# A change to a kernel

A Trainium2 kernel in raw Bass. Each change is traced through the code before it is run; then its result is given, and at the end why.

## The inputs

From the reference program:

~~~python
D_MODEL = 1024
BATCH = 1
SEQ = 256
DEPTH = 1
DEC_BATCH = 8
DEC_SEQ = 4
PAST_LEN = 2048
PAGE_SIZE = 128
GDN_HEADS = 8
GDN_DK = 128
GDN_DV = 128
GDN_CONV = 4
GDN_CHUNK = 64
QK_W = GDN_HEADS * GDN_DK
V_W = GDN_HEADS * GDN_DV
QKV_W = 2 * QK_W + V_W
CONF_DIM = D_MODEL
CONF_WIDTH = 31
MEM_LEN = 256
XA_HEADS = 4
XA_DH = D_MODEL // XA_HEADS
N_EXPERTS = 32
TOP_K = 4
D_FF = D_MODEL
SWIGLU_ALPHA = 1.702
SWIGLU_LIMIT = 7.0
SPLITS = (QKV_W, QKV_W + V_W, QKV_W + V_W + GDN_HEADS, QKV_W + V_W + 2 * GDN_HEADS,
          QKV_W + V_W + 2 * GDN_HEADS + 2 * CONF_DIM)
N_IN = SPLITS[-1] + 2 * D_MODEL
kernel_name = "hybrid_gdn_conformer_memxattn_moe_step"
~~~

The reference program's inputs, by name, type and shape:

~~~text
x_prompt: float32 [1, 256, 1024]
x_sample: float32 [8, 4, 1024]
mem_prompt: float32 [1, 256, 1024]
state_gdn: float32 [1, 8, 8, 128, 128]
state_gdn_conv: float32 [1, 8, 3, 3072]
state_conf_conv: float32 [1, 8, 30, 1024]
cache_mem_k: float32 [1, 8, 256, 4, 256]
cache_mem_v: float32 [1, 8, 256, 4, 256]
norm_mix: float32 [1, 1024]
w_in: float32 [1, 1024, 8208]
gdn_conv_w: float32 [1, 4, 3072]
gdn_a_log: float32 [1, 8]
gdn_dt_bias: float32 [1, 8]
gdn_norm: float32 [1, 128]
gdn_o: float32 [1, 1024, 1024]
conf_conv_w: float32 [1, 31, 1024]
conf_conv_b: float32 [1, 1024]
conf_ln_g: float32 [1, 1024]
conf_ln_b: float32 [1, 1024]
conf_pw2: float32 [1, 1024, 1024]
conf_pw2_b: float32 [1, 1024]
w_out: float32 [1, 1024, 1024]
norm_xa: float32 [1, 1024]
norm_mem: float32 [1, 1024]
xa_q: float32 [1, 1024, 1024]
xa_kv: float32 [1, 1024, 2048]
xa_o: float32 [1, 1024, 1024]
norm_ffn: float32 [1, 1024]
router_w: float32 [1, 1024, 32]
router_b: float32 [1, 32]
moe_w1: float32 [1, 32, 1024, 2048]
moe_b1: float32 [1, 32, 2048]
moe_w2: float32 [1, 32, 1024, 1024]
moe_b2: float32 [1, 32, 1024]
norm_final: float32 [1024]
~~~

## The kernel

This version passes the check below. Parts that the changes do not touch are left out, as marked.

~~~python
from contextlib import ExitStack
import concourse.bass as bass
from concourse import mybir
F32 = mybir.dt.float32
I32 = mybir.dt.int32
BF16 = mybir.dt.bfloat16
ALU = mybir.AluOpType
ACT = mybir.ActivationFunctionType
AX = mybir.AxisListType.X
P = 128
D = 1024
KC = D // P
SEQ, NB, DT = 256, 8, 4
NS = NB * DT
T = SEQ + NS
TT = (T + P - 1) // P
TROWS = [P, P, NS]
H = 8
GC = 4
QC = 3 * H
GM = GC - 1
GLEN = GM + SEQ + NB * (GM + DT)
CW = 31
CM = CW - 1
CLEN = CM + SEQ + NB * (CM + DT)
# ... lines 26 to 34 left out
def build(nc, d):
    with ExitStack() as ctx:
        def sb(name, shape, dt=F32):
            return ctx.enter_context(nc.sbuf_tensor(name, shape, dt))
        def sem(name):
            return ctx.enter_context(nc.semaphore(name))
        bank = [ctx.enter_context(nc.psum_tensor(f"bank{i}", [P, 512], F32)) for i in range(8)]
        ident = sb("ident", [P, P])
        ones = sb("ones", [P, P])
        level_mask = sb("level_mask", [P, LEVELS, P])
# ... lines 45 to 50 stand in the diff
        prm = sb("prm", [P, NPT * P])
        abias = sb("abias", [P, 2, H])
        rbias = sb("rbias", [P, E])
        w_ab = sb("w_ab", [P, KC, 2 * H])
        w_router = sb("w_router", [P, KC, E])
        ring = sb("ring", [P, RING, 2048])
        xT = sb("xT", [P, KC, T])
        hT = sb("hT", [P, KC, T])
        arena = sb("arena", [P, 19200])
        SC = sb("SC", [P, 3, T])
        sg = sb("sg", [P, 2, T])
        rounds = sb("rounds", [1, 2, E], I32)
        A_QKV, A_Z = 0, QC * GLEN
        A_CV = A_Z + KC * T
        A_SA = A_CV + KC * CLEN
        A_SB = A_SA + KC * T
        assert A_SB + KC * T <= 19200
        def at(off, *shape):
            n = 1
            for s in shape:
                n *= s
            v = arena[:, off:off + n]
            if len(shape) == 2:
                return v.rearrange("p (a b) -> p a b", a=shape[0])
            if len(shape) == 3:
                return v.rearrange("p (a b c) -> p a b c", a=shape[0], b=shape[1])
            return v
        qkv = at(A_QKV, QC, GLEN)
        zs = at(A_Z, KC, T)
        cvx = at(A_CV, KC, CLEN)
        gate_a = at(A_SA, KC, T)
        gate_b = at(A_SB, KC, T)
# ... lines 83 to 93 left out
        def vec(name, k):
            return prm[:, VEC[name] + k:VEC[name] + k + 1]
# ... lines 96 to 129 left out
        w_here = [sem(f"w_here{i}") for i in range(RING)]
        w_free = sem("w_free")
        ld_x, ld_par, ld_conf, ld_gdn, ld_small = [sem(f"ld_{n}") for n in ("x", "par", "conf", "gdn", "small")]
        ld_mem, ld_state, masks_made, pads_made, tr_done, proj_done = [
            sem(n) for n in ["ld_mem", "ld_state", "masks_made", "pads_made", "tr_done", "proj_done"]]
        sq_made, sq_used, root_in, root_made, norm_made, act_self = [
            sem(n) for n in ["sq_made", "sq_used", "root_in", "root_made", "norm_made", "act_self"]]
        dve_self, pool_self, sig_made, acc_made, ab_done, ab_dve = [
            sem(n) for n in ["dve_self", "pool_self", "sig_made", "acc_made", "ab_done", "ab_dve"]]
        ab_act, g_pe, g_dve, g_act, g_pool, st_out = [
            sem(n) for n in ["ab_act", "g_pe", "g_dve", "g_act", "g_pool", "st_out"]]
        stores, conf_tail_made, gdn_tail_made, conf_s_made, conf_made, conv_made = [
            sem(n) for n in ["stores", "conf_tail_made", "gdn_tail_made", "conf_s_made", "conf_made", "conv_made"]]
        mean_done, mean_read, centred, scaled, silu_made, st_conf_rows = [
            sem(n) for n in ["mean_done", "mean_read", "centred", "scaled", "silu_made", "st_conf_rows"]]
        st_gdn_rows, l2_read, l2_root, gl_made, banks_clear, gc_done = [
            sem(n) for n in ["st_gdn_rows", "l2_read", "l2_root", "gl_made", "banks_clear", "gc_done"]]
        gc_read, unit_made, o_made, scores_done, max_made, exp_made = [
            sem(n) for n in ["gc_read", "unit_made", "o_made", "scores_done", "max_made", "exp_made"]]
        probs_made, pt_done, pt_made, xo_done, xo_made, s_scores = [
            sem(n) for n in ["probs_made", "pt_done", "pt_made", "xo_done", "xo_made", "s_scores"]]
        sT_made, v_used, logits_done, chosen_made, counts_done, rounds_made = [
            sem(n) for n in ["sT_made", "v_used", "logits_done", "chosen_made", "counts_done", "rounds_made"]]
        p_made, pg_made, xg_done, xg_evac, gate_made, sigm_made = [
            sem(n) for n in ["p_made", "pg_made", "xg_done", "xg_evac", "gate_made", "sigm_made"]]
        act_made, ysb_made, yt_done, ytok_evac, cg_done, cg_evac = [
            sem(n) for n in ["act_made", "ysb_made", "yt_done", "ytok_evac", "cg_done", "cg_evac"]]
        scat_done, scat_add, ex_self, ex_pe, ex_dve, ex_actv = [
            sem(n) for n in ["scat_done", "scat_add", "ex_self", "ex_pe", "ex_dve", "ex_actv"]]
        lo_made, hi_made, gates_made, gates_T_done, gates_T_made, b2_done = [
            sem(n) for n in ["lo_made", "hi_made", "gates_made", "gates_T_done", "gates_T_made", "b2_done"]]
        b2_added, ld_b2, xlo_evac, yhi_evac, ylo_made, cgl_made = [
            sem(n) for n in ["b2_added", "ld_b2", "xlo_evac", "yhi_evac", "ylo_made", "cgl_made"]]
# ... lines 163 to 168 stand in the diff
            n = {}
            def link(ins, signal=None, value=None, wait=True, lag=0):
                to = s if signal is None else signal
                n[to.name] = n.get(to.name, 0) + 1
                ins.then_inc(to, 1)
                if wait:
# ... lines 175 to 186 left out
        gdn_hist = qkv[:, :, GM + SEQ:GLEN].rearrange("p c (b s) -> p c b s", s=GM + DT)
# ... lines 188 to 198 left out
        gdn_tail = at(A_SA + QC * P, QC, GM + NB * GM)
# ... lines 200 to 210 left out
        J_GLU, J_QKV, J_Z, J_GATE, J_PW2, J_O, J_OUT, J_KV, J_XQ, J_XO = 0, 16, 40, 48, 64, 72, 80, 88, 96, 104
        NP_GLU, NP_QKV, NP_Z, NP_GATE, NP_PW2, NP_O, NP_OUT = 0, 8, 20, 24, 32, 36, 40
        NP_KV, NP_XQ, NP_CACHE, NP_XO = 44, 52, 56, 72
        def job_ready(eng, j):
            eng.wait_ge(proj_done, j + 1)
        def job_left(eng, j):
            eng.wait_ge(proj_free[j % 4], j // 4 + 1)
        def proj_bank(j):
            return bank[j % 4][:, 0:T]
        def s4(ap):
            return ap.rearrange("p (b s) -> p b s", s=DT)
        def conf_new(c):
            return conf_hist[:, c, :, CM:CM + DT]
        hflat = hT[:, :, :].rearrange("p k t -> p (k t)")
        w3 = TT * P
        G = {}
        for n, name in enumerate(["decay", "mt", "pt", "x", "y", "ct0"]):
# ... lines 228 to 233 stand in the diff
            G[name] = at(A_CV + n * w3, TT, P)
        states = at(A_CV + 8 * w3, NB, P)
        rest = at(A_CV + 8 * w3 + NB * P, 368)
        assert 8 * w3 + NB * P + 368 <= KC * CLEN
# ... lines 238 to 240 left out
        vn_s = rest[0:NS, 160:288]
        k_last = rest[0:NS, 288:289]
        k_last_p = rest[0:NS, 292:324]
        s_one, vn0, vn1 = sg[:, 0, 0:P], sg[:, 0, P:2 * P], sg[:, 1, 0:P]
        s_fin = sg[:, 1, P:2 * P]
        small = at(A_SB + KC * T, 264)
        def small3(i):
            return small[:, i:i + 24].rearrange("p (t n) -> p t n", t=TT)
# ... lines 249 to 256 stand in the diff
                n *= x
            v = arena[:, off:off + (n + 1) // 2].bitcast(BF16)[:, 0:n]
            if len(shape) == 2:
# ... lines 260 to 264 left out
        mem_rows = at(0, 2, D)
# ... lines 266 to 290 left out
        ex_y_hi, ex_y_lo = half(9280, D)[0:CAP], half(9792, D)[0:CAP]
        ex_cg_hi, ex_cg_lo = half(10304, T)[0:CAP], half(10448, T)[0:CAP]
        ex_onehot, ex_pg = half(10592, TT, CAP), at(10688, TT, CAP)
        b2_rows = at(10880, D)[0:E]
        gates_T = at(11904, T)[0:E]
        w_lo = [half(12544 + 1024 * i, 2 * D) for i in range(6)] + [
# ... lines 297 to 304 stand in the diff
        XP, XD, XA = 4 + KC, 18 + KC, 4
        def at_least(eng, s, v):
            if not isinstance(v, int) or v > 0:
# ... lines 308 to 348 left out
        def _(sp):
            for n, src in enumerate(pieces):
# ... lines 351 to 359 left out
                sp.dma_start(dst.rearrange("p (k n) -> p k n", k=src.shape[1]), src).then_inc(w_here[n % RING], 16)
# ... lines 361 to 376 left out
        def _(pool):
# ... lines 378 to 395 left out
            own(pool.tensor_tensor(causal[0:NS, 1, 0:NS], level_mask[0:NS, 0, 0:NS], level_mask[0:NS, 1, 0:NS], ALU.add))
            own(pool.tensor_tensor(causal[0:NS, 1, 0:NS], causal[0:NS, 1, 0:NS], ident[0:NS, 0:NS], ALU.add))
            own(pool.memset(batch_of[:, :], 1.0))
            own(pool.affine_select(out=batch_of[:, :], in_=batch_of[:, :], compare_op=ALU.is_ge, fill=0.0,
                                   base=0, pattern=[[-DT, NB]], channel_multiplier=1))
            own(pool.affine_select(out=batch_of[:, :], in_=batch_of[:, :], compare_op=ALU.is_ge, fill=0.0,
                                   base=DT - 1, pattern=[[DT, NB]], channel_multiplier=-1))
            own(pool.memset(last_of[:, :], 0.0))
# ... lines 404 to 409 stand in the diff
            pool.wait_ge(tr_free[1], 3)
            own(pool.memset(qkv[:, :, 0:GM], 0.0), pads_made)
            pool.wait_ge(conf_tail_made, KC)
            for j in range(CW):
# ... lines 414 to 421 left out
                for lo, hi, c0 in wj:
                    w = prm[:, c0:c0 + hi - lo].unsqueeze(2).unsqueeze(3).to_broadcast((P, hi - lo, NB, DT))
                    x = conf_hist[:, lo:hi, :, j:j + DT]
                    out = conf_acc if j == 0 else conf_tmp
                    last = own(pool.tensor_tensor(out[:, lo:hi], x, w, ALU.mult))
                if j:
# ... lines 428 to 433 stand in the diff
                own(pool.tensor_copy(gl_wide, gl[:, :, h:h + 1].to_broadcast((P, TT, P))))
# ... lines 435 to 441 stand in the diff
                step(pool, g_dve, DVE_STEPS, h, "xt0")
                for l in range(1, LEVELS):
                    if l >= 3:
# ... lines 445 to 447 left out
                    m = level_mask[:, l:l + 1, :].to_broadcast((P, n, P))
                    own(pool.tensor_tensor(ct[:, 0:n, :], G["mt"][:, 0:n, :], m, ALU.mult), g_pool)
                step(pool, g_pe, PE_STEPS, h, "sample")
                own(pool.tensor_tensor(states, states, G["eg"][:, 2, DT - 1:NS:DT].unsqueeze(2).to_broadcast((P, NB, P)),
# ... lines 452 to 462 left out
        def _(pe):
# ... lines 464 to 476 left out
            sq = [0]
            def sum_squares(b, n=KC, cols_=T, lag=0):
                for k in range(n):
                    pe.wait_ge(sq_made, sq[0] + 1)
                    mm(bank[b][:, 0:cols_], ones[:, :], SC[:, sq[0] % 2, 0:cols_],
                       start=(k == 0), stop=(k == n - 1)).then_inc(sq_used, 1)
                    sq[0] += 1
            def piece(n):
                pe.wait_ge(w_here[n % RING], 16 * (n // RING + 1))
            def project(job, n0, pieces_, rhs):
                for p_ in range(pieces_):
                    piece(n0 + p_)
                    w = dense(n0 + p_)
                    for half in range(2):
                        j = job + 2 * p_ + half
                        if j >= 4:
                            job_left(pe, j - 4)
                        for k in range(KC):
                            last = mm(proj_bank(j), w[:, k, P * half:P * (half + 1)], rhs(k),
                                      start=(k == 0), stop=(k == KC - 1))
                        last.then_inc(proj_done, 1)
            pe.wait_ge(masks_made, 1)
# ... lines 499 to 504 left out
            sum_squares(6)
            pe.wait_ge(norm_made, 1)
            x = lambda k: hT[:, k, :]
            project(J_GLU, NP_GLU, 8, x)
            project(J_QKV, NP_QKV, 2, x)
            pe.wait_ge(conf_tail_made, KC)
# ... lines 511 to 519 stand in the diff
            pe.wait_ge(tr_free[0], 15)
            pe.wait_ge(tr_free[1], 15)
            for t in range(TT):
                for k in range(KC):
# ... lines 524 to 545 stand in the diff
                last = mm(bank[7][:, 8 * t:8 * t + 8], causal[:, t // 2, :], gl[:, t, :], start=True, stop=True)
            last.then_inc(gc_done, 1)
            def tiles(b, lhsT, rhs, n=TT, small=True):
                for t in range(n):
                    r = P if t < 2 or not small else NS
                    last = mm(bank[b][0:r, P * t:P * t + r], lhsT(t), rhs(t), start=True, stop=True)
                return last
            r_ = lambda t: P if t < 2 else NS
# ... lines 554 to 570 left out
            for h in range(H):
# ... lines 572 to 577 left out
                for l in range(1, LEVELS):
# ... lines 579 to 603 left out
                    if l == 5:
                        D_("vnT")
                        tp(bank[5][0:NS, P:2 * P], vnT_s, ident[:, :]).then_inc(g_pe, 1)
# ... lines 607 to 639 left out
                mm(bank[6][:, P:2 * P], vn1, G["pt"][:, 1, :], start=False, stop=True)
                mm(bank[6][:, 2 * P:2 * P + NS], vn_s, G["pt"][0:NS, 2, 0:NS], start=True, stop=True)
                mm(bank[7][:, 3 * P:4 * P], G["kd"][:, 1, :], vn1, start=True, stop=True).then_inc(g_pe, 1)
                D_("states")
# ... lines 644 to 650 stand in the diff
            project(J_OUT, NP_OUT, 4, lambda k: gate_a[:, k, :])
            pe.wait_ge(ld_mem, 16)
            for t in range(2):
                for half in range(2):
                    turn([(mem_rows[:, t, P * (4 * half + i):P * (4 * half + i + 1)], P) for i in range(4)])
            sum_squares(7, KC, ML)
            pe.wait_ge(norm_made, 3)
            sum_squares(6)
# ... lines 659 to 672 left out
            pe.wait_ge(norm_made, 4)
# ... lines 674 to 756 left out
            pe.wait_ge(norm_made, 5)
# ... lines 758 to 826 left out
            def scatter(c, y, g_, signal):
# ... lines 828 to 831 left out
                mm(out, y[1][:, f_], g_[0], start=False, stop=True).then_inc(signal, 1)
# ... lines 833 to 894 left out
            pe.wait_ge(norm_made, 6)
# ... lines 896 to 899 left out
        def _(act):
            own = chain(act, act_self)
            A = nc.scalar.activation
            sq, root = [0], [0]
            def squares(src, n=KC, cols_=T):
                for k in range(n):
                    if sq[0] >= 2:
                        act.wait_ge(sq_used, sq[0] - 1)
                    A(SC[:, sq[0] % 2, 0:cols_], src(k), ACT.Square).then_inc(sq_made, 1)
                    sq[0] += 1
            def take_root(cols_=T):
                root[0] += 1
                act.wait_ge(root_in, root[0])
                A(SC[:, 2, 0:cols_], SC[:, 2, 0:cols_], ACT.Sqrt).then_inc(root_made, 1)
            def sigmoid(n, src, **kw):
                if n >= 2:
                    act.wait_ge(*sg_reader[n - 2])
                A(sg[:, n % 2, :], src, ACT.Sigmoid, **kw).then_inc(sig_made, 1)
            def read_bank(n, dst, shape, rows=P, w=512):
                act.wait_ge(tr_done, n + 1)
                A(dst, view(4 + n % 2, rows, w, shape), ACT.Copy).then_inc(tr_free[n % 2], 1)
            act.dma_start(st_x[:, 0:2, :], d["x_prompt"][0].rearrange("(t p) n -> p t n", p=P)).then_inc(ld_x, 16)
            act.dma_start(st_x[0:NS, 2, :], d["x_sample"].rearrange("b s n -> (b s) n")).then_inc(ld_x, 16)
# ... lines 923 to 937 left out
            act.dma_start(st_gdn[0:NB * GM, :], d["state_gdn_conv"][0].rearrange("b s n -> (b s) n")).then_inc(ld_gdn, 16)
# ... lines 939 to 941 left out
            act.dma_start(rbias[:, :], d["router_b"].to_broadcast((P, E))).then_inc(ld_small, 16)
            act.dma_start(abias[:, 0, :], d["gdn_dt_bias"].to_broadcast((P, H))).then_inc(ld_small, 16)
            act.dma_start(abias[:, 1, :], d["gdn_a_log"].to_broadcast((P, H))).then_inc(ld_small, 16)
            act.dma_start(d["out_conf_s"][0][:, 0:CM - DT, :], d["state_conf_conv"][0][:, DT:CM, :]).then_inc(stores, 16)
            act.wait_ge(tr_free[0], 3)
            act.wait_ge(tr_free[1], 3)
            squares(lambda k: xT[:, k, :])
            take_root()
            for c in range(KC):
                j = J_GLU + 4 * (c // 2) + 2 + c % 2
                job_ready(act, j)
                sigmoid(c, proj_bank(j))
            def q_raw(c):
                j = J_QKV + c
                job_ready(act, j)
                if c == 0:
# ... lines 958 to 964 stand in the diff
                own(A(conf_rows[0:CM + NS, 512 * i:512 * i + 512], bank_rows(act, N_IN_JOBS + i, CM + NS), ACT.Copy),
                    tr_free[(N_IN_JOBS + i) % 2], (N_IN_JOBS + i) // 2 + 1)
            act.dma_start(d["out_conf_p"][0, 0], conf_rows[0:CM, :]).then_inc(st_conf_rows, 16)
            for b in range(NB):
                act.dma_start(d["out_conf_s"][0, b, CM - DT:CM, :],
# ... lines 970 to 1016 stand in the diff
                D_ = lambda name: step(act, g_dve, DVE_STEPS, h, name)
                P_ = lambda name: step(act, g_pe, PE_STEPS, h, name)
                flat = lambda n_: G[n_].rearrange("p a b -> p (a b)")
# ... lines 1020 to 1026 left out
                A(flat("x"), bank[6][:, 0:w3], ACT.Copy).then_inc(g_act, 1)
                for l in range(1, LEVELS):
                    for c in "ab":
                        t_ = chain_tiles(c, l)
                        P_(f"y{c}{l}")
                        A(flat("y")[:, P * t_[0]:P * (t_[-1] + 1)], bank[Y_BANK[c]][:, P * t_[0]:P * (t_[-1] + 1)],
                          ACT.Copy).then_inc(g_act, 1)
                    if l == 2:
                        P_("w_s")
                        A(flat("nwt")[:, SEQ:T], bank[5][:, 3 * P:3 * P + NS], ACT.Copy, scale=-1.0).then_inc(g_act, 1)
                    if l == 4:
                        P_("sample")
                        A(w_q_s.rearrange("p b i s -> p (b i s)"), bank[4][:, 0:64], ACT.Copy).then_inc(g_act, 1)
                P_("w")
                A(flat("nwt")[:, P:2 * P], bank[6][:, 3 * P:4 * P], ACT.Copy, scale=-1.0).then_inc(g_act, 1)
# ... lines 1042 to 1048 stand in the diff
            act.wait_ge(tr_free[1], 17)
            squares(lambda k: memT[:, k, :], KC, ML)
            take_root(ML)
            for j in range(J_OUT + 4, J_OUT + 8):
                job_left(act, j)
            squares(lambda k: xT[:, k, :])
            take_root()
# ... lines 1056 to 1066 left out
            for c in range(KC):
                j = J_XQ + c
                job_ready(act, j)
                A(xq[:, c, :], proj_bank(j), ACT.Copy).then_inc(proj_free[j % 4], 1)
            sc = XC ** -0.5 * P ** -0.5
            for u in range(2 * XH + 1):
# ... lines 1073 to 1078 left out
                if u:
# ... lines 1080 to 1082 left out
                    A(xo[:, XC * h:XC * h + XC, P * t:P * (t + 1)],
                      bank[4 + v % 2][:, ML:2 * ML].rearrange("p (c n) -> p c n", c=XC), ACT.Copy).then_inc(xo_made, 1)
# ... lines 1085 to 1091 left out
            A(probs[:, 0, :], bank[6][:, 0:ML], ACT.Copy).then_inc(sT_made, 1)
# ... lines 1093 to 1098 left out
            A(xo[:, :, SEQ:T], bank[5][:, 0:KC * NS].rearrange("p (c n) -> p c n", c=KC), ACT.Copy).then_inc(xo_made, 1)
# ... lines 1100 to 1109 left out
            def extra(e, first):
                n, r0 = load_rounds(act, e)
                with act.If(n > 0):
                    with act.Fori(0, n) as j:
                        r = act.snap(r0 + j)
                        act.wait_ge(ex_pe, r * XP + XPE["gather"])
                        A(flat3(ex_xg_lo), bank[3][:, 0:KC * CAP], ACT.Copy).then_inc(ex_actv, 1)
                        act.wait_ge(ex_dve, r * XD + XDVE["gate"])
                        A(sig_, gate_, ACT.Sigmoid, scale=1.702).then_inc(ex_actv, 1)
                        act.wait_ge(ex_pe, r * XP + XPE["gates"])
                        A(ex_cg_hi, bank[5][0:CAP, 0:T], ACT.Copy).then_inc(ex_actv, 1)
# ... lines 1121 to 1130 left out
            def gates_in(e):
                act.wait_ge(cg_done, e)
                A(cg_hi, bank[5][0:CAP, 0:T], ACT.Copy).then_inc(cg_evac, 1)
            def expert(e, first, last_one):
# ... lines 1135 to 1138 left out
                A(sig_, gate_, ACT.Sigmoid, scale=1.702).then_inc(sigm_made, 1)
                if not last_one:
                    act.wait_ge(xg_done, e + 2)
                    A(flat3(xg_lo), bank[3][:, 0:KC * CAP], ACT.Copy).then_inc(xlo_evac, 1)
            act.wait_ge(rounds_made, 1)
            act.wait_ge(xg_done, 1)
            A(flat3(xg_lo), bank[3][:, 0:KC * CAP], ACT.Copy).then_inc(xlo_evac, 1)
# ... lines 1146 to 1158 left out
            for i in (1, 3, 5):
                r = TROWS[i // 2]
                act.wait_ge(tr_done, 76 + i + 1)
                A(y_rows[0:r, i // 2, 512:1024], bank[4 + i % 2][0:r, :], ACT.Copy).then_inc(tr_free[1], 1)
# ... lines 1163 to 1165 left out
            act.dma_start(d["out_y_s"].rearrange("b s n -> (b s) n"), y_rows[0:NS, 2, :]).then_inc(stores, 16)
            act.wait_ge(stores, 16 * 5)
            act.wait_ge(st_conf_rows, 16 * (1 + NB))
# ... lines 1169 to 1172 left out
        def _(dve):
            own = chain(dve, dve_self)
            V = nc.vector
            tt, ts, stt, cp = V.tensor_tensor, V.tensor_scalar, V.scalar_tensor_tensor, V.tensor_copy
            sq, root, norm = [0], [0], [0]
            def norm_root(b, scale, eps, n=KC, cols_=T):
                sq[0] += n
                root[0] += 1
                dve.wait_ge(sq_used, sq[0])
                ts(SC[:, 2, 0:cols_], bank[b][:, 0:cols_], scale, eps, ALU.mult, ALU.add).then_inc(root_in, 1)
                dve.wait_ge(root_made, root[0])
                own(V.reciprocal(SC[:, 2, 0:cols_], SC[:, 2, 0:cols_]))
            def rms(src, gain, dst, b=6, cols_=T):
                norm_root(b, 1.0 / D, 1e-6, KC, cols_)
# ... lines 1187 to 1193 stand in the diff
            for n, (kind, srcs, dst, shape) in enumerate(in_jobs):
                read_bank(n, dst, shape, P, sum(r for _, r in srcs))
            rms(lambda k: xT[:, k, :], "norm_mix", lambda k: hT[:, k, :])
            for c in range(KC):
                j = J_GLU + 4 * (c // 2) + c % 2
                job_ready(dve, j)
                dve.wait_ge(sig_made, c + 1)
# ... lines 1201 to 1207 left out
            for c in range(0, KC, 2):
                pair = [(c + i, bank[6 + i][:, 0:SEQ]) for i in range(2)]
                for k, acc in pair:
                    own(ts(acc, cvx[:, k, 0:SEQ], conf_w(0, k), vec("conf_conv_b", k), ALU.mult, ALU.add), lag=1)
                for j in range(1, CW):
                    for k, acc in pair:
                        own(stt(acc, cvx[:, k, j:j + SEQ], conf_w(j, k), acc, ALU.mult, ALU.add), lag=1)
                for k, acc in pair:
                    own(cp(cvx[:, k, 0:SEQ], acc))
# ... lines 1217 to 1236 stand in the diff
                own(ts(acc, qkv[:, c, 0:SEQ], gdn_w(0, c), None, ALU.mult), lag=1)
                own(ts(acs, gdn_hist[:, c, :, 0:DT], gdn_w(0, c), None, ALU.mult), lag=1)
                for i in range(1, GC):
                    own(stt(acc, qkv[:, c, i:i + SEQ], gdn_w(i, c), acc, ALU.mult, ALU.add), lag=1)
                    if i < GC - 1:
                        own(stt(acs, gdn_hist[:, c, :, i:i + DT], gdn_w(i, c), acs, ALU.mult, ALU.add), lag=1)
                    else:
# ... lines 1244 to 1296 stand in the diff
            own(tt(kb_s, tmp_a, beta, ALU.mult))
            def tile_rows(t):
                return slice(0, P if t < 2 else NS)
            for h in range(H):
# ... lines 1301 to 1303 left out
                for t in range(TT):
                    own(ts(G["decay"][:, t, :], bank[0][:, P * t:P * (t + 1)], gc[:, t, h:h + 1], 0.0,
# ... lines 1306 to 1325 left out
                for l in range(1, LEVELS):
                    for c in "ab":
# ... lines 1328 to 1330 left out
                        if l < LEVELS - 1:
                            own(tt(fl("x")[:, s_], fl("x")[:, s_], bank[X_BANK[c]][:, s_], ALU.subtract),
                                g_dve, wait=False)
                        own(tt(fl("xt")[:, s_], fl("xt")[:, s_], bank[Z_BANK[c]][:, s_], ALU.subtract),
                            g_dve, wait=False)
# ... lines 1336 to 1351 left out
                own(cp(vn1, bank[7][:, 2 * P:3 * P]), g_dve)
                dve.wait_ge(decayed_states, h + 1)
                for i in range(2):
                    s_ = states[:, 4 * i:4 * i + 4, :].rearrange("p b n -> p (b n)")
                    own(tt(s_, s_, bank[4 + i][:, :], ALU.add), g_dve if i else dve_self)
                P_("out")
                own(cp(qkv[:, 2 * H + h, 0:SEQ], bank[6][:, 0:SEQ]))
                own(tt(s4(qkv[:, 2 * H + h, SEQ:T]), s4(bank[6][:, SEQ:T]), w_q_s[:, :, 1, :], ALU.add))
# ... lines 1360 to 1372 stand in the diff
                own(tt(gate_a[:, c, :], proj_bank(j), gate_a[:, c, :], ALU.mult))
                own(tt(gate_a[:, c, :], gate_a[:, c, :], gate_b[:, c, :], ALU.add), proj_free[j % 4], j // 4 + 1)
            def residual(j0):
                for c in range(KC):
                    j = j0 + c
                    job_ready(dve, j)
                    own(tt(xT[:, c, :], xT[:, c, :], proj_bank(j), ALU.add), proj_free[j % 4], j // 4 + 1)
# ... lines 1380 to 1404 left out
            def values_low(b):
# ... lines 1406 to 1409 left out
                tt(v_lo[b % 2], ring[:, n % RING, :], high(ring[:, n % RING, :]), ALU.subtract).then_inc(v_lo_made, 1)
# ... lines 1411 to 1511 left out
            def low(e, k):
                w = ring[:, w_slot(k), :]
                dve.wait_ge(w_here[w_slot(k)], e * 16 + w_count(k))
                tt(w_lo[k], w, high(w), ALU.subtract).then_inc(lo_made, 1)
            def extra(e, first):
                n, r0 = load_rounds(dve, e)
                with dve.If(n > 0):
                    pc = lambda t, r: ex_place[0:r, t:t + 1]
                    c0 = [0]
                    with dve.Fori(0, n) as j:
                        r = dve.snap(r0 + j)
                        def link(ins, *_):
                            c0[0] += 1
                            ins.then_inc(ex_dve, 1)
# ... lines 1526 to 1563 left out
            def cg_low(e):
                dve.wait_ge(cg_evac, e)
                tt(cg_lo, bank[5][0:CAP, 0:T], cg_hi, ALU.subtract).then_inc(cgl_made, 1)
# ... lines 1567 to 1570 left out
            def expert(e, first, last_one, at_):
                n = [0]
                def link(ins, s=None, v=None):
                    if s is None:
                        n[0] += 1
                        ins.then_inc(ex_self, 1)
                        dve.wait_ge(ex_self, at_ + n[0])
                    else:
                        ins.then_inc(s, 1)
# ... lines 1580 to 1595 left out
                if not last_one:
                    dve.wait_ge(xg_done, e + 2)
                    cp(flat3(xg_hi), bank[0][:, 0:KC * CAP]).then_inc(xg_evac, 1)
# ... lines 1599 to 1604 left out
            for t in range(TT):
                ins = one_hot(onehot, lambda t, r: place[0:r, t, 0:1], t)
# ... lines 1607 to 1650 left out
~~~

## The check

Each version is built for the chip and then run in the instruction-level simulator with its race detector on. The run must end, and the outputs must be finite and agree with the reference within bounds. A version can fail by a data race, a semaphore race, a deadlock, NaN or inf, wrong values, a read of memory that it has not written, or a refusal by the build. The simulator fills memory that was never written with NaN and refuses most reads of bytes that still belong to an earlier tile. The race detector takes semaphore waits and drains, with what follows from them, as order. Queue order serves between TensorE's matmuls and transposes, except in the row-tile case below; on another engine it does not order a compute instruction's write after an earlier compute instruction's read, whatever the distance. It also counts as data races, when nothing orders them, two engines on one PSUM bank and 32-partition quadrant, reads included; two matmuls from different row tiles of one tiling mode into one bank and quadrant; and two Pool instructions in which different Q7 cores both read or both write the same 16 partitions, the cores being counted from each operand's start partition. A wait on an engine's compute instruction covers its earlier compute instructions. Most reads of SBUF or PSUM bytes last written under another tensor's name are refused, padding included.

## Change 1, to the kernel above

~~~diff
--- before.py
+++ after.py
@@ -45,6 +45,7 @@
         causal = sb("causal", [P, 2, P])
         batch_of = sb("batch_of", [NS, NB])
         last_of = sb("last_of", [NS, NS])
+        pick = sb("pick", [P, 4 * H - 1])
         slot_id = sb("slot_id", [P, CAP])
         slot_int = sb("slot_int", [P, CAP], I32)
         NPT = 10
@@ -163,6 +164,7 @@
         rows_done, kv_turned, spread_made, decayed_states, st_prompt = [
             sem(n) for n in ["rows_done", "kv_turned", "spread_made", "decayed_states", "st_prompt"]]
         v_lo_made = sem("v_lo_made")
+        z_made, l2_done, l2_inv = [sem(n) for n in ["z_made", "l2_done", "l2_inv"]]
         tr_free = [sem(f"tr_free{i}") for i in range(2)]
         proj_free = [sem(f"proj_free{i}") for i in range(4)]
         def chain(eng, s):
@@ -228,6 +230,7 @@
             G[name] = hflat[:, n * w3:(n + 1) * w3].rearrange("p (a b) -> p a b", a=TT)
         N_HELD = NP_O + RING - 1
         v_wide = ring[0:NS, N_HELD % RING, 0:NB * P].rearrange("p (b n) -> p b n", b=NB)
+        row_sel = hflat[0:2 * H, 0:2 * H * P].rearrange("p (n m) -> p n m", n=2 * H)
         SC_flat = SC[:, :, :].rearrange("p a t -> p (a t)")
         gl_wide, beta_wide = [SC_flat[:, w3 * i:w3 * (i + 1)].rearrange("p (a b) -> p a b", a=TT) for i in range(2)]
         for n, name in enumerate(["ct1", "kbg", "kd", "vb", "nwt", "qg", "eg", "xt"]):
@@ -249,8 +252,8 @@
         ab = small[:, 0:48].rearrange("p (t n) -> p t n", t=TT)
         beta, gl, gc, kb_s, tmp_a, tmp_b = [small3(48 + 24 * i) for i in range(6)]
         ea = small[:, 192:200]
-        conf_acc = at(A_Z + D, KC * NS).rearrange("p (c b s) -> p c b s", c=KC, b=NB)
-        conf_tmp = at(A_Z + D + KC * NS, KC * NS).rearrange("p (c b s) -> p c b s", c=KC, b=NB)
+        conf_acc = at(A_SA, KC * NS).rearrange("p (c b s) -> p c b s", c=KC, b=NB)
+        conf_tmp = at(A_SA + KC * NS, KC * NS).rearrange("p (c b s) -> p c b s", c=KC, b=NB)
         def half(off, *shape):
             n = 1
             for x in shape:
@@ -297,8 +300,9 @@
             hflat[:, 1024 * i:1024 * (i + 1)].bitcast(BF16) for i in range(2)]
         y_rows = at(0, TT, D)
         sg_reader = ([(proj_free[j % 4], j // 4 + 1) for j in [J_GLU + 4 * (c // 2) + c % 2 for c in range(KC)]]
-                     + [(proj_free[j % 4], j // 4 + 1) for j in range(J_Z, J_Z + KC)]
-                     + [(conv_made, c + 1) for c in range(QC)] + [(silu_made, k + 1) for k in range(KC)])
+                     + [(z_made, c + 1) for c in range(KC)]
+                     + [(silu_made, k + 1) for k in range(KC - 1)] + [(norm_made, 2)]
+                     + [(conv_made, c + 1) for c in range(QC)])
         XPE = {"gather": 1, "hidden": 2, "gates": 3, "output": 4, "scatter": 5}
         XDVE = {"onehot": 4, "xg": 9, "gate": 11, "act": 15, "cg": 16, "y": 18, "add": 19}
         XACT = {"xg": 1, "sig": 2, "cg": 3, "y": 4}
@@ -404,6 +408,8 @@
             own(pool.tensor_copy(last_of[:, DT - 1:NS:DT], batch_of[:, :]))
             own(pool.iota(slot_int[:, :], pattern=[[1, CAP]], base=0, channel_multiplier=0))
             own(pool.tensor_copy(slot_id[:, :], slot_int[:, :]))
+            own(pool.memset(pick[:, :], 0.0))
+            own(pool.memset(pick[:, 2 * H - 1:2 * H], 1.0))
             own(pool.memset(small[:, :], 0.0), masks_made)
             own(pool.memset(cvx[:, :, 0:CM], 0.0), pads_made)
             pool.wait_ge(tr_free[0], 3)
@@ -428,6 +434,10 @@
                     a = conf_acc.rearrange("p c b s -> p (c b s)")
                     t = conf_tmp.rearrange("p c b s -> p (c b s)")
                     own(pool.tensor_tensor(a, a, t, ALU.add), conf_s_made if j == CW - 1 else pool_self)
+            for c in range(KC):
+                pool.wait_ge(sig_made, KC + c + 1)
+                job_left(pool, J_Z + c)
+                own(pool.tensor_tensor(zs[:, c, :], zs[:, c, :], sg[:, c % 2, :], ALU.mult), z_made)
             def load_states(h):
                 pool.dma_start(states, d["state_gdn"][0, :, h].rearrange("b k v -> k b v")).then_inc(ld_state, 16)
             def spread(h):
@@ -435,7 +445,7 @@
                 own(pool.tensor_copy(beta_wide, beta[:, :, h:h + 1].to_broadcast((P, TT, P))), spread_made)
             pool.wait_ge(ab_act, 1)
             pool.wait_ge(gl_made, 1)
-            pool.wait_ge(unit_made, 2 * H)
+            pool.wait_ge(l2_read, 2 * H)
             spread(0)
             load_states(0)
             for h in range(H):
@@ -511,9 +521,17 @@
             for half in range(2):
                 turn([(conf_tail[:, 4 * half + i, :], P) for i in range(4)])
             project(J_QKV + 4, NP_QKV + 2, 10, x)
-            project(J_Z, NP_Z, 4, x)
+            project(J_Z, NP_Z, 2, x)
+            pe.wait_ge(conf_made, KC)
+            for k in range(KC):
+                last = mm(bank[6][:, 0:T], ones[:, :], cvx[:, k, 0:T], start=(k == 0), stop=(k == KC - 1))
+            last.then_inc(mean_done, 1)
+            project(J_Z + 4, NP_Z + 2, 2, x)
+            pe.wait_ge(mean_read, 1)
+            sum_squares(6)
             for g_ in range(N_GDN_JOBS):
-                pe.wait_ge(gdn_tail_made, 4 * g_ + 4)
+                for j in range(J_QKV + 4 * g_, J_QKV + 4 * g_ + 4):
+                    job_left(pe, j)
                 turn([(gdn_tail[:, 4 * g_ + i, :], P) for i in range(4)])
             project(J_GATE, NP_GATE, 8, x)
             pe.wait_ge(ld_small, 16 * 5)
@@ -524,22 +542,26 @@
                     last = mm(bank[4][0:TROWS[t], 16 * t:16 * t + 16], hT[:, k, tile_cols[t]], w_ab[:, k, :],
                               start=(k == 0), stop=(k == KC - 1))
             last.then_inc(ab_done, 1)
-            pe.wait_ge(conf_made, KC)
-            pe.wait_ge(conv_made, QC)
-            for k in range(KC):
-                last = mm(bank[6][:, 0:T], ones[:, :], cvx[:, k, 0:T], start=(k == 0), stop=(k == KC - 1))
-            last.then_inc(mean_done, 1)
-            pe.wait_ge(mean_read, 1)
-            sum_squares(6)
             pe.wait_ge(norm_made, 2)
             project(J_PW2, NP_PW2, 4, lambda k: cvx[:, k, 0:T])
+            def l2_sums(count):
+                for n in range(count):
+                    pe.wait_ge(sq_made, sq[0] + 1)
+                    mm(bank[6][0:count, 0:T], pick[:, 2 * H - 1 - n:2 * H - 1 - n + count], SC[:, sq[0] % 2, :],
+                       start=(n == 0), stop=(n == count - 1)).then_inc(sq_used, 1)
+                    sq[0] += 1
+            def l2_spread(n0, count):
+                pe.wait_ge(l2_inv, 1 if n0 == 0 else 2)
+                for n in range(count):
+                    if n >= 2:
+                        pe.wait_ge(l2_read, n0 + n - 1)
+                    mm(bank[4 + n % 2][:, 0:T], row_sel[0:count, n, :], SC[0:count, 2, :],
+                       start=True, stop=True).then_inc(l2_done, 1)
             pe.wait_ge(ab_dve, 1)
-            def l2_sums(n0, count):
-                for n in range(n0, n0 + count):
-                    if n >= 2:
-                        pe.wait_ge(l2_read, n - 1)
-                    sum_squares(4 + n % 2, 1)
-            l2_sums(0, 2 * H)
+            pe.wait_ge(conv_made, QC)
+            pe.wait_ge(masks_made, 2)
+            l2_sums(2 * H)
+            l2_spread(0, 2 * H)
             pe.wait_ge(gl_made, 1)
             pe.wait_ge(banks_clear, 1)
             for t in range(TT):
@@ -644,7 +666,8 @@
                 if h + 1 < H:
                     head_columns(h + 1)
                 D_("head")
-            l2_sums(2 * H, H)
+            l2_sums(H)
+            l2_spread(2 * H, H)
             pe.wait_ge(o_made, H)
             project(J_O, NP_O, 4, lambda k: qkv[:, 2 * H + k, 0:T])
             job_left(pe, J_OUT - 4), job_left(pe, J_OUT - 3), job_left(pe, J_OUT - 2), job_left(pe, J_OUT - 1)
@@ -958,7 +981,10 @@
                     act.wait_ge(pads_made, 2)
                     act.wait_ge(tr_free[0], 11)
                 A(qkv[:, c, GM:GM + SEQ], proj_bank(j)[:, 0:SEQ], ACT.Copy)
-                A(gdn_hist[:, c, :, GM:GM + DT], s4(proj_bank(j)[:, SEQ:T]), ACT.Copy).then_inc(proj_free[j % 4], 1)
+                A(gdn_hist[:, c, :, GM:GM + DT], s4(proj_bank(j)[:, SEQ:T]), ACT.Copy)
+                A(gdn_tail[:, c, 0:GM], proj_bank(j)[:, SEQ - GM:SEQ], ACT.Copy)
+                A(gdn_tail[:, c, GM:GM + NB * GM].rearrange("p (b s) -> p b s", s=GM),
+                  s4(proj_bank(j)[:, SEQ:T])[:, :, DT - GM:DT], ACT.Copy).then_inc(proj_free[j % 4], 1)
             for c in range(4):
                 q_raw(c)
             for i in range(2):
@@ -970,47 +996,56 @@
                               conf_rows[CM + DT * b:CM + DT * (b + 1), :]).then_inc(st_conf_rows, 16)
             for c in range(4, QC):
                 q_raw(c)
-            for c in range(KC):
+            act.wait_ge(st_conf_rows, 16 * (1 + NB))
+            def z_in(c):
                 j = J_Z + c
                 job_ready(act, j)
                 sigmoid(KC + c, proj_bank(j))
+                A(zs[:, c, :], proj_bank(j), ACT.Copy).then_inc(proj_free[j % 4], 1)
+            for c in range(6):
+                z_in(c)
+            act.wait_ge(centred, KC)
+            squares(lambda k: cvx[:, k, 0:T])
+            for c in range(6, KC):
+                z_in(c)
+            take_root()
             n0 = N_IN_JOBS + N_CONF_JOBS
+            act.wait_ge(conf_made, KC)
             for i in range(N_GDN_JOBS):
                 own(A(gdn_rows[0:GM + NB * GM, 512 * i:512 * i + 512], bank_rows(act, n0 + i, GM + NB * GM), ACT.Copy),
                     tr_free[(n0 + i) % 2], (n0 + i) // 2 + 1)
             act.dma_start(d["out_gconv_p"][0, 0], gdn_rows[0:GM, :]).then_inc(st_gdn_rows, 16)
             act.dma_start(d["out_gconv_s"][0].rearrange("b s n -> (b s) n"),
                           gdn_rows[GM:GM + NB * GM, :]).then_inc(st_gdn_rows, 16)
+            for k in range(KC):
+                act.wait_ge(scaled, k + 1)
+                sigmoid(2 * KC + k, cvx[:, k, 0:T], bias=vec("conf_ln_b", k))
             act.wait_ge(st_gdn_rows, 32)
+            def qkv_sigmoid(c):
+                act.wait_ge(acc_made, c + 1)
+                sigmoid(3 * KC + c, bank[6 + c % 2][:, 0:T])
             for i in range(16):
                 j = J_GATE + i
                 job_ready(act, j)
                 g_ = gate_a if i < KC else gate_b
                 A(g_[:, i % KC, :], proj_bank(j), ACT.Sigmoid).then_inc(proj_free[j % 4], 1)
-                for c in range(QC * i // 16, QC * (i + 1) // 16):
-                    act.wait_ge(acc_made, c + 1)
-                    sigmoid(2 * KC + c, bank[6 + c % 2][:, 0:T])
-            act.wait_ge(centred, KC)
-            squares(lambda k: cvx[:, k, 0:T])
-            take_root()
-            for k in range(KC):
-                act.wait_ge(scaled, k + 1)
-                sigmoid(2 * KC + QC + k, cvx[:, k, 0:T], bias=vec("conf_ln_b", k))
+                if i:
+                    qkv_sigmoid(i - 1)
+            for c in range(15, QC):
+                qkv_sigmoid(c)
             act.wait_ge(ab_dve, 1)
             own(A(beta, ab[:, :, H:2 * H], ACT.Sigmoid), ab_act)
             own(A(tmp_a, tmp_a, ACT.Exp, scale=-1.0))
             own(A(ea, abias[:, 1, :], ACT.Exp))
             own(A(tmp_a, tmp_a, ACT.Ln, bias=1.0), ab_act)
-            def l2(n0, count, src):
-                for n in range(n0, n0 + count + 1):
-                    if n < n0 + count:
-                        if n >= 2 * H:
-                            pass
-                        squares(lambda k: src(n), 1)
-                    if n > n0:
-                        act.wait_ge(l2_read, n)
-                        A(sg[:, (n - 1) % 2, :], sg[:, (n - 1) % 2, :], ACT.Sqrt).then_inc(l2_root, 1)
-            l2(0, 2 * H, lambda n: qkv[:, n, 0:T])
+            def l2(n0, count):
+                for n in range(n0, n0 + count):
+                    squares(lambda k: qkv[:, n, 0:T], 1)
+                root[0] += 1
+                act.wait_ge(root_in, root[0])
+                A(SC[0:count, 2, :], SC[0:count, 2, :], ACT.Sqrt).then_inc(root_made, 1)
+            act.wait_ge(conv_made, QC)
+            l2(0, 2 * H)
             act.wait_ge(gc_read, 1)
             own(A(tmp_a, gc, ACT.Exp), ab_act)
             for h in range(H):
@@ -1042,7 +1077,7 @@
                 P_("s1")
                 A(s_one, bank[7][:, P:2 * P], ACT.Copy).then_inc(g_act, 1)
             step(act, g_dve, DVE_STEPS, H - 1, "head")
-            l2(2 * H, H, lambda n: qkv[:, n, 0:T])
+            l2(2 * H, H)
             act.wait_ge(proj_done, J_OUT)
             act.dma_start(mem_rows[:, :, :], d["mem_prompt"][0].rearrange("(t p) n -> p t n", p=P)).then_inc(ld_mem, 16)
             act.wait_ge(tr_free[0], 17)
@@ -1187,7 +1222,8 @@
                 norm[0] += 1
                 for k in range(KC):
                     ins = stt(dst(k), src(k), vec(gain, k), SC[:, 2, 0:cols_], ALU.mult, ALU.mult)
-                    own(ins, norm_made if k == KC - 1 else dve_self, norm[0] if k == KC - 1 else None)
+                    if k == KC - 1:
+                        own(ins, norm_made, norm[0])
             def read_bank(n, dst, shape, rows=P, w=512):
                 dve.wait_ge(tr_done, n + 1)
                 own(cp(dst, view(4 + n % 2, rows, w, shape)), tr_free[n % 2], n // 2 + 1)
@@ -1217,20 +1253,33 @@
             dve.wait_ge(conf_s_made, 1)
             for c in range(KC):
                 own(ts(s4(cvx[:, c, SEQ:T]), conf_acc[:, c], vec("conf_conv_b", c), None, ALU.add), conf_made)
-            dve.wait_ge(st_conf_rows, 16 * (1 + NB))
-            for c in range(KC):
-                j = J_Z + c
-                dve.wait_ge(sig_made, KC + c + 1)
-                own(tt(zs[:, c, :], proj_bank(j), sg[:, c % 2, :], ALU.mult), proj_free[j % 4], j // 4 + 1)
-            for c in range(QC):
-                j = J_QKV + c
+            dve.wait_ge(mean_done, 1)
+            own(ts(SC[:, 2, :], bank[6][:, 0:T], 1.0 / D, None, ALU.mult), mean_read)
+            for k in range(KC):
+                own(tt(cvx[:, k, 0:T], cvx[:, k, 0:T], SC[:, 2, :], ALU.subtract), centred, wait=False)
+            norm_root(6, 1.0 / D, 1e-5)
+            def silu(k):
+                dve.wait_ge(sig_made, 2 * KC + k + 1)
+                if k == KC - 1:
+                    norm[0] += 1
+                own(stt(cvx[:, k, 0:T], cvx[:, k, 0:T], vec("conf_ln_b", k), sg[:, k % 2, :], ALU.add, ALU.mult),
+                    silu_made if k < KC - 1 else norm_made, norm[0] if k == KC - 1 else None, wait=(k == KC - 1))
+            for k in range(KC):
+                own(stt(cvx[:, k, 0:T], cvx[:, k, 0:T], vec("conf_ln_g", k), SC[:, 2, :], ALU.mult, ALU.mult), scaled,
+                    wait=False)
+                if k:
+                    silu(k - 1)
+            silu(KC - 1)
+            for j in range(J_QKV + QC - 4, J_QKV + QC):
                 job_left(dve, j)
-                own(cp(gdn_tail[:, c, 0:GM], qkv[:, c, SEQ:GM + SEQ]))
-                own(cp(gdn_tail[:, c, GM:GM + NB * GM].rearrange("p (b s) -> p b s", s=GM),
-                       gdn_hist[:, c, :, DT:DT + GM]), gdn_tail_made)
             def swish(c):
-                dve.wait_ge(sig_made, 2 * KC + c + 1)
+                dve.wait_ge(sig_made, 3 * KC + c + 1)
                 own(tt(qkv[:, c, 0:T], bank[6 + c % 2][:, 0:T], sg[:, c % 2, :], ALU.mult), conv_made)
+            def gate_conf(c):
+                j = J_PW2 + c
+                job_ready(dve, j)
+                own(stt(gate_b[:, c, :], proj_bank(j), vec("conf_pw2_b", c), gate_b[:, c, :], ALU.add, ALU.mult),
+                    proj_free[j % 4], j // 4 + 1)
             for c in range(QC):
                 acc = bank[6 + c % 2][:, 0:SEQ]
                 acs = s4(bank[6 + c % 2][:, SEQ:T])
@@ -1244,53 +1293,36 @@
                         own(stt(acs, gdn_hist[:, c, :, i:i + DT], gdn_w(i, c), acs, ALU.mult, ALU.add), acc_made, wait=False)
                 if c:
                     swish(c - 1)
+                if c > QC - KC:
+                    gate_conf(c - 1 - (QC - KC))
+                if c == QC - KC:
+                    dve.wait_ge(ab_done, 1)
+                    dve.wait_ge(masks_made, 2)
+                    own(cp(ab[:, 0:2, :].rearrange("p t n -> p (t n)"), bank[4][:, 0:32]))
+                    own(cp(ab[0:NS, 2, :], bank[4][0:NS, 32:48]))
+                    own(tt(tmp_b, ab[:, :, 0:H], abias[:, 0:1, :].to_broadcast((P, TT, H)), ALU.add))
+                    own(stt(tmp_a, tmp_b, -1.0, tmp_b, ALU.mult, ALU.max), ab_dve)
             swish(QC - 1)
-            dve.wait_ge(mean_done, 1)
-            own(ts(SC[:, 2, :], bank[6][:, 0:T], 1.0 / D, None, ALU.mult), mean_read)
-            for k in range(KC):
-                own(tt(cvx[:, k, 0:T], cvx[:, k, 0:T], SC[:, 2, :], ALU.subtract), centred)
-            norm_root(6, 1.0 / D, 1e-5)
-            for k in range(KC):
-                own(stt(cvx[:, k, 0:T], cvx[:, k, 0:T], vec("conf_ln_g", k), SC[:, 2, :], ALU.mult, ALU.mult), scaled)
-                if k:
-                    dve.wait_ge(sig_made, 2 * KC + QC + k)
-                    own(stt(cvx[:, k - 1, 0:T], cvx[:, k - 1, 0:T], vec("conf_ln_b", k - 1), sg[:, (k - 1) % 2, :],
-                            ALU.add, ALU.mult), silu_made)
-            dve.wait_ge(sig_made, 3 * KC + QC)
-            norm[0] += 1
-            own(stt(cvx[:, KC - 1, 0:T], cvx[:, KC - 1, 0:T], vec("conf_ln_b", KC - 1), sg[:, (KC - 1) % 2, :],
-                    ALU.add, ALU.mult), norm_made, norm[0])
-            dve.wait_ge(ab_done, 1)
-            dve.wait_ge(masks_made, 2)
-            own(cp(ab[:, 0:2, :].rearrange("p t n -> p (t n)"), bank[4][:, 0:32]))
-            own(cp(ab[0:NS, 2, :], bank[4][0:NS, 32:48]))
-            own(tt(tmp_b, ab[:, :, 0:H], abias[:, 0:1, :].to_broadcast((P, TT, H)), ALU.add))
-            own(stt(tmp_a, tmp_b, -1.0, tmp_b, ALU.mult, ALU.max), ab_dve)
-            for c in range(KC):
-                j = J_PW2 + c
-                job_ready(dve, j)
-                own(stt(gate_b[:, c, :], proj_bank(j), vec("conf_pw2_b", c), gate_b[:, c, :], ALU.add, ALU.mult),
-                    proj_free[j % 4], j // 4 + 1)
+            gate_conf(KC - 1)
+            def l2(n0, count, scale, eps, spread_to):
+                sq[0] += count
+                root[0] += 1
+                for r, f in spread_to:
+                    own(ts(row_sel[0:count, r, :], ident[0:count, r].unsqueeze(2).to_broadcast((count, r.stop - r.start, P)),
+                           f, None, ALU.mult))
+                dve.wait_ge(sq_used, sq[0])
+                ts(SC[0:count, 2, :], bank[6][0:count, 0:T], scale, eps, ALU.mult, ALU.add).then_inc(root_in, 1)
+                dve.wait_ge(root_made, root[0])
+                own(V.reciprocal(SC[0:count, 2, :], SC[0:count, 2, :]), l2_inv)
+            l2(0, 2 * H, 1.0, 1e-6, ((slice(0, H), P ** -0.5), (slice(H, 2 * H), 1.0)))
+            for n in range(2 * H):
+                dve.wait_ge(l2_done, n + 1)
+                own(tt(qkv[:, n, 0:T], qkv[:, n, 0:T], bank[4 + n % 2][:, 0:T], ALU.mult), l2_read, wait=False)
             for b in (2, 3):
                 last = own(V.memset(bank[b][:, 2 * P:3 * P], 0.0), banks_clear if b == 3 else dve_self)
             dve.wait_ge(ab_act, 2)
             own(stt(tmp_b, tmp_b, 0.0, tmp_a, ALU.max, ALU.add))
             own(stt(gl, tmp_b, -1.0, ea.unsqueeze(1).to_broadcast((P, TT, H)), ALU.mult, ALU.mult), gl_made)
-            def l2(n0, count, finish, scale, eps):
-                for n in range(n0, n0 + count + 1):
-                    if n < n0 + count:
-                        sq[0] += 1
-                        dve.wait_ge(sq_used, sq[0])
-                        a, b = (scale(n), eps(n))
-                        own(ts(sg[:, n % 2, :], bank[4 + n % 2][:, 0:T], a, b, ALU.mult, ALU.add), l2_read)
-                    if n > n0:
-                        m = n - 1
-                        dve.wait_ge(l2_root, n)
-                        own(V.reciprocal(sg[:, m % 2, :], sg[:, m % 2, :]))
-                        finish(m)
-            def unit(m):
-                own(tt(qkv[:, m, 0:T], qkv[:, m, 0:T], sg[:, m % 2, :], ALU.mult), unit_made)
-            l2(0, 2 * H, unit, lambda n: float(P) if n < H else 1.0, lambda n: (float(P) if n < H else 1.0) * 1e-6)
             dve.wait_ge(gc_done, 1)
             own(cp(gc, bank[7][:, 0:24].rearrange("p (t n) -> p t n", t=TT)), gc_read)
             dve.wait_ge(ab_act, 3)
@@ -1360,13 +1392,16 @@
                 if h:
                     dve.wait_ge(st_prompt, 16 * h)
                 own(stt(s_fin, s_one, G["eg"][:, 1, P - 1:P], bank[7][:, 3 * P:4 * P], ALU.mult, ALU.add), g_dve)
-            def head_norm(m):
-                h = m - 2 * H
-                own(stt(qkv[:, m, 0:T], qkv[:, m, 0:T], vec("gdn_norm", 0), sg[:, m % 2, :], ALU.mult, ALU.mult))
-                own(tt(qkv[:, m, 0:T], qkv[:, m, 0:T], zs[:, h, :], ALU.mult), o_made)
             dve.wait_ge(st_out, 16 * H)
             dve.wait_ge(st_prompt, 16 * H)
-            l2(2 * H, H, head_norm, lambda n: 1.0 / P, lambda n: 1e-6)
+            dve.wait_ge(z_made, KC)
+            l2(2 * H, H, 1.0 / P, 1e-6, ((slice(0, H), 1.0),))
+            for n in range(H):
+                m = 2 * H + n
+                dve.wait_ge(l2_done, m + 1)
+                own(stt(qkv[:, m, 0:T], qkv[:, m, 0:T], vec("gdn_norm", 0), bank[4 + n % 2][:, 0:T], ALU.mult, ALU.mult),
+                    l2_read)
+                own(tt(qkv[:, m, 0:T], qkv[:, m, 0:T], zs[:, n, :], ALU.mult), o_made, wait=False)
             for c in range(KC):
                 j = J_O + c
                 job_ready(dve, j)
~~~

### Trace

1. The diff, in order.
 - New SBUF `pick` [128, 31]; new semaphores `z_made`, `l2_done`, `l2_inv`; `row_sel` over `hflat[0:16, 0:2048]`.
 - `conf_acc`/`conf_tmp` move from A_Z+1024 to A_SA..A_SA+512. `sg_reader` is reordered: GLU, z (8), conf silu (7 plus `norm_made` 2), qkv (24).
 - Pool: fills `pick`, multiplies `zs` by `sg`, and waits `l2_read` 16 instead of `unit_made`.
 - PE: the conf mean and squares on bank 6 move into the Z projection; gdn turns wait on `job_left`; l2 becomes sums in bank 6 plus spreads in banks 4/5.
 - ACT: writes `gdn_tail` and raw `zs`; squares, roots and sigmoids are reordered.
 - DVE: fewer self waits in `rms`; conf norm comes before the qkv convolution; `gate_conf` is interleaved; l2 is rewritten.

2. `pick` and space. It adds 124 bytes per partition and three semaphores; the printed names come to roughly 110 plus RING, under the 256 on the core, of which some are reserved. Both memsets precede the `small` memset that raises `masks_made` to 2, and PE has `pe.wait_ge(masks_made, 2)` before use. For count 16, `pick[:, 15-n:31-n]` puts the 1 (column 15) at column n: n=0 gives 15:31, n=7 gives 8:24, n=15 gives 0:16. For count 8 the slices are 15-n:23-n. All stay inside 31, and row n receives sum n.

3. The moved conf buffers. Does A_SA hold live data? `gdn_tail` starts at A_SA+3072, clear of 512. ACT now waits `conf_made` 8 before writing `gdn_rows`, and the gates follow `st_gdn_rows` 32, so DVE has read `conf_acc` by then. Pool starts after `conf_tail_made` 8, later than all input turns on DVE. The places of `conf_tail` and `gdn_rows` are in left-out lines; nothing printed shows an overlap.

4. `gdn_tail` values. Old source `qkv[.., SEQ:SEQ+3]` is tokens 253..255, which is `proj_bank(j)[:, SEQ-GM:SEQ]`. Old `gdn_hist[.., 4:7]` is new tokens 1..3, which is `DT-GM:DT`. The `proj_free` increment sits on the last of four ACT reads, and PE's four `job_left` waits per turn cover the writes.

5. The z path. `z_in` waits `st_conf_rows` 144 first, so the row DMAs have finished with A_Z. Sigmoid n=8 waits `sg_reader[6]`, n=10 waits `z_made` 1, n=15 waits `z_made` 6, n=16 waits `z_made` 7: each is the reader two slots back. Pool waits `sig_made` 9+c and `job_left(J_Z + c)`, which covers the raw copy. Its operands are all SBUF, so the PSUM ban on GpSimd does not arise.

6. Does the early mean deadlock? PE does jobs 40..43, waits `conf_made` 8 (DVE after Pool's taps), writes bank 6, then does jobs 44..47. ACT does z 0..5 (jobs 40..45), all issued before PE's `mean_read` wait, then `squares`. Jobs 46, 47 need 42, 43 freed, which ACT has done. Pool reaches z after its taps, which do not depend on z. No cycle.

7. Conf norm without self waits. DVE reads `SC[:, 2]` in the `centred` loop, then overwrites it in `norm_root`. Queue order would not serve, but `sq_used` 16 follows PE, ACT's squares and `centred` 8. The scale writes to `cvx` follow `root_made` 2, which follows ACT's reads. In `silu(k)`, `sig_made` 17+k implies `scaled` k+1. Slots: ACT n=18 waits `silu_made` 1; n=23 waits `silu_made` 6. The last silu raises `norm_made` to 2, matching entry 23.

8. The qkv convolution. Sigmoid 24+c uses slot c%2; c=0 waits `silu_made` 7, c=1 `norm_made` 2, c=2 `conv_made` 1, c=23 `conv_made` 22. Banks 6/7 alternate: acc(c) is written after swish(c-2), while ACT reads the other bank. First write of bank 6 follows the root read through `root_made`. DVE's `job_left` for jobs 36..39 covers all raw qkv.

9. Interleaved work at c=16 and later. `ab_done` needs J_GATE through job 63, so gate 11 freed, so qkv sigmoid 10: DVE has passed it. `gate_conf(0)` at c=17 reads `gate_b[0]` (gate 8); job 64 required job 60 (gate 12) freed, so the write is ordered. Job 68 needs `gate_conf(0)`, job 71 needs `gate_conf(3)`: both occur before DVE waits on them.

10. `row_sel` over `hT`. Who still reads `hT`? PE's last reader is the ab matmul, and DVE has waited `ab_done`. Later G tiles there are written after DVE has waited `l2_done` 16 or Pool `l2_read` 16. It is the same tensor name, fully written for 16 partitions and 16 rows.

11. l2 arithmetic and counts. ACT and DVE both reach root 3 and squares 32. Bank 6 is free because PE waits `conv_made` 24. 1/sqrt(s+1e-6) times P^-0.5 equals the old 1/sqrt(P·s+P·1e-6). The spread matmul has K=16, M=128, all row tile 0. Spread n=2 waits `l2_read` 1, n=15 waits 14. Bank 4's ab read is covered by `ab_dve`, bank 5's rows by `tr_free[1]` 15.

12. `gl_wide`/`beta_wide` cover SC_flat 0..768, overlapping `SC[:, 2]` at 576. Pool's `l2_read` 16 comes after all spreads, so PE has finished reading. `unit_made` loses its increments; its printed waiter was changed. No other waiter is printed. PE's q and k reads are covered by `gl_made`, which now follows the unit multiplies on DVE.

13. Second l2. PE and ACT wait on DVE's "head"; root 4, squares 40. `l2_spread(16, 8)` n=2 waits `l2_read` 17. Bank 4/5 earlier readers are behind "head"; the later turns are behind `o_made` 8. DVE waits `z_made` 8 before `zs`. The dropped waits in `rms` are covered by the last write's `norm_made`.

14. Weighing. No fault follows from the printed lines. The residual risk is the unseen placement of `conf_tail` and an unseen `unit_made` waiter. The riskiest new access is Pool's write of `beta_wide` over the inverse roots, closed by `pool.wait_ge(l2_read, 2 * H)`. The forecast is a pass.

Verdict before the run: it passes the check (chance of passing: 77 in 100).

### Result

The version passed the check.

## Why change 1 passed

A near version deadlocked:

~~~text
DeadlockException: Deadlock detected!
simulate(): machine quiescent with 51 timeline(s) still parked — deadlock:
  core 0 I-11046: parked on SemWait { wait: SyncWait { sync_type: semaphore, id: 132, ant_name: Some("sig_made"), wait_mode: sem_ge_imm, wait_value: Some(26), wait_reg: None }, receive_overhead_ns: 7 }
  core 0 I-122: parked on SemWait { wait: SyncWait { sync_type: semaphore, id: 123, ant_name: Some("proj_done"), wait_mode: sem_ge_imm, wait_value: Some(56), wait_reg: None }, receive_overhead_ns: 0 }
[cut]
~~~

From that version to this one:

~~~diff
--- before.py
+++ after.py
@@ -302,5 +302,6 @@
         sg_reader = ([(proj_free[j % 4], j // 4 + 1) for j in [J_GLU + 4 * (c // 2) + c % 2 for c in range(KC)]]
                      + [(z_made, c + 1) for c in range(KC)]
-                     + [(silu_made, k + 1) for k in range(KC)] + [(conv_made, c + 1) for c in range(QC)])
+                     + [(silu_made, k + 1) for k in range(KC - 1)] + [(norm_made, 2)]
+                     + [(conv_made, c + 1) for c in range(QC)])
         XPE = {"gather": 1, "hidden": 2, "gates": 3, "output": 4, "scatter": 5}
         XDVE = {"onehot": 4, "xg": 9, "gate": 11, "act": 15, "cg": 16, "y": 18, "add": 19}
~~~

The change could most easily have broken at the `sg` slot guard. `sigmoid` runs `act.wait_ge(*sg_reader[n - 2])`, and the conf silu entries now stand before the qkv ones. The last silu raises `norm_made`, not `silu_made`: `silu_made if k < KC - 1 else norm_made`. So `silu_made` stops at 7, and `[(norm_made, 2)]` makes entry 23 reachable.

The near version's entry 23 was `silu_made` 8. `qkv_sigmoid(1)` is n = 25 and waits on that entry, so ACT stops with `sig_made` at 25. DVE's `swish(1)` needs 3·8 + 1 + 1 = 26, the value in the message. ACT is then at gate i = 2, with jobs 48 to 50 freed. PE completes job 54 and stops at job 55, which needs job 51 freed, so `proj_done` stays at 55 and the wait for 56 parks. That waiter is not identified by the message.

In the earlier kernel the last silu also raised `norm_made`, and its list also held a `silu_made` 8 entry. There it was entry 47 of 48, and the last sigmoid, n = 47, reads entry 45, so it was never awaited. The deciding rule, that a wait needs enough increments, comes from the code and the message.

On a chip. No chip run of this version is shown, and a pass in the simulator leaves that open.

The trace in hindsight. The forecast was right. Steps 7 and 8 decided it: "The last silu raises `norm_made` to 2, matching entry 23" and "c=1 `norm_made` 2" are the counts whose absence parked the near version.

Step 9 is false in "so qkv sigmoid 10": gate 11 is freed after `qkv_sigmoid(9)` and before `qkv_sigmoid(10)`, since i = 11 runs the gate first and then `qkv_sigmoid(i - 1)`. The finding stands, as DVE has passed `acc_made` 10 by c = 16.

Step 3 rested on the left-out placement of `conf_tail` and `gdn_rows`, step 12 on no unseen `unit_made` waiter; the pass settles both for the checker.

To carry over. When a list of (semaphore, count) guards is reordered, check that each entry now awaited names the semaphore its instruction really increments, including a last iteration that signals another one; an entry formerly past the last index used may never have been tested.
